# A change to a kernel

A Trainium2 kernel in raw Bass. Each change is traced through the code before it is run; then its result is given, and at the end why.

## The inputs

From the reference program:

~~~python
D_MODEL = 1024
BATCH = 1
SEQ = 256
DEPTH = 2
GRID_W = 64
CTX_LEN = 256
Q_BLOCK = 128
ROPE_BASE = 10000.0
EPS = 1e-6
MLA_HEADS = 8
MLA_NOPE = 64
MLA_ROPE = 32
MLA_QK = MLA_NOPE + MLA_ROPE
MLA_V = 64
MLA_Q_RANK = 384
MLA_KV_RANK = 256
GQA_HEADS = 8
GQA_KV_HEADS = 2
GQA_GROUP = GQA_HEADS // GQA_KV_HEADS
GQA_DIM = 64
FOUR_GROUPS = 4
FOUR_GROUP_DIM = 128
FOUR_WIDTH = FOUR_GROUPS * FOUR_GROUP_DIM
D_FF = 2816
CONV_W = 3
N_BRANCH = 3
KV_COLS = MLA_KV_RANK + MLA_ROPE + 2 * GQA_KV_HEADS * GQA_DIM
Q_COLS = MLA_Q_RANK + GQA_HEADS * GQA_DIM
FOUR_START = KV_COLS + Q_COLS
GATE_START = FOUR_START + FOUR_WIDTH
IN_COLS = GATE_START + N_BRANCH * D_MODEL
A_HEADS = 8
A_HEAD_DIM = 64
A_WIDTH = A_HEADS * A_HEAD_DIM
DILATED_PATTERNS = ((128, 1), (512, 4), (2048, 16))
A_HALF_STEPS = 64
A_BLOCK = 64
REL_BUCKETS = 32
REL_MAX_DISTANCE = 1024
B_HEADS = 4
B_KEY_DIM = 128
B_VAL_DIM = 256
B_K_WIDTH = B_HEADS * B_KEY_DIM
B_V_WIDTH = B_HEADS * B_VAL_DIM
CHUNK = 32
def setup_inputs(seed=0):
    out = dict(first_inputs(seed))
    for name, value in second_inputs(seed + 1).items():
        if name != "x":
            out[name + "_2"] = value
    return out
def setup_inputs(seed=0):
    import zlib
    import numpy as np
    out = dict(_drawn_inputs(seed))
    spreads = {}
    factors = {'ctx': 2.968,
     'b_mod': 3.808,
     'g_norm1': 8.0,
     'g_norm2': 6.056,
     'g_cq': 8.0,
     'g_ckv': 8.0,
     'g_qn_mla': 8.0,
     'g_kn_mla': 8.0,
     'g_qn_gqa': 8.0,
     'g_kn_gqa': 8.0,
     'conv_b': 8.0,
     'gla_gate_up_2': 2.674,
     'gla_gate_bias_2': 7.741,
     'gla_norm_2': 28.764,
     'hgrn_lower_bounds_2': 8.0,
     'hgrn_norm_2': 25.542,
     'rel_bias_2': 8.0}
    for name, (base, spread) in spreads.items():
        noise = np.random.default_rng([zlib.crc32(name.encode()), seed]).standard_normal(out[name].shape)
        drawn = base * np.exp(spread * noise) if base else spread * noise
        out[name] = __import__('jax').numpy.asarray(drawn.astype(out[name].dtype))
    for name, factor in factors.items():
        out[name] = (out[name] * factor).astype(out[name].dtype)
    return out
~~~

## The kernel

This version passes the check below. Parts that the changes do not touch are left out, as marked.

~~~python
from contextlib import ExitStack
import concourse.bass as bass
import numpy as np
from concourse import mybir
F32 = mybir.dt.float32
F32R = mybir.dt.float32r
U32 = mybir.dt.uint32
ALU = mybir.AluOpType
ACT = mybir.ActivationFunctionType
AX = mybir.AxisListType
P = 128
D = 1024
KD = D // P
SEQ = 256
# ... lines 15 to 36 left out
KM = MIX // P
AT_QA, AT_KA, AT_VA, AT_QB, AT_KB, AT_VB = 0, 512, 1024, 1536, 2048, 2560
AT_LR, AT_GATE_AB = 3584, 3616
C_HEADS, C_DIM = 12, 128
C_WIDTH = C_HEADS * C_DIM
GROUP = 2
C_GROUPS = C_HEADS // GROUP
CHUNK = 32
CHUNKS = SEQ // CHUNK
# ... lines 46 to 53 left out
COLS = 256
CHUNK8 = KD * COLS
DOWN_ROWS = (6, 6, 5, 5)
AFTER_DOWN = tuple(COLS * k for k in DOWN_ROWS[1:] + (KD,))
OUT_ROWS = 6
# ... lines 59 to 71 left out
class Units:
# ... lines 73 to 83 left out
    def made_now(self):
        return self.made if self.loop is None else self.loop[0] * self.loop[1] + self.made
# ... lines 86 to 93 left out
    def leave(self, times):
        _, events, per, made, reads = self.loop
# ... lines 96 to 99 left out
class Tally:
# ... lines 101 to 110 left out
    def leave(self, times):
        _, per, n = self.loop
# ... lines 113 to 117 left out
    def next(self, loads=1):
# ... lines 119 to 138 left out
def two_block_kernel(nc, a, out):
    ctx = ExitStack()
    with ctx:
# ... lines 142 to 160 left out
        RAW, SPLIT, ACTS, X = (sum(SIZES[:i]) for i in range(4))
# ... lines 162 to 173 left out
        def view(at, *shape):
            return shaped(rows(P, at, int(np.prod(shape))), shape)
# ... lines 176 to 223 left out
        xT = parts("x_turned", ACTS, KD, SEQ)
        sgT = view(ACTS + 4096, KM, SEQ)
        resets = view(ACTS + 7168, 512)
        ones = view(ACTS + 7680, P)
        tri = nc.alloc_sbuf_tensor_at("tri", [P, 2, P], U32, offset=arena_at + 4 * (ACTS + 7840))
# ... lines 229 to 235 stand in the diff
        qbT, kbT = view(X + 17920, 4, SEQ), view(X + 18944, 4, SEQ)
        vb = view(X + 19968, 2, D)
        gate_ab = view(X + 22016, 2, 4, SEQ)
        lrT = rows(2 * GATE_RANK, X + 24064, SEQ)
        up_sb = shaped(rows(2 * GATE_RANK, X + 16384, 2 * 512), (2, 512))
# ... lines 241 to 248 left out
        c_in = [view(X + 17920 + i * 3072, 6, 512) for i in range(2)]
        C_Q, C_K, C_G, C_V = 0, 1, 3, 5
# ... lines 251 to 256 left out
        gemm_done = sem("gemm_done")
        bank_read = [sem(f"bank_read{i}") for i in range(GEMM_BANKS)]
        dve_done, act_done = sem("dve_done"), sem("act_done")
# ... lines 260 to 275 left out
        d_ready, exps_ready = sem("d_ready"), sem("exps_ready")
# ... lines 277 to 289 left out
        def _(pe):
            u = Units()
            ring = Ring(landed)
            fine = Tally(fine_ready)
# ... lines 294 to 296 left out
            def weights(loads=1):
                s, v = ring.next(loads)
# ... lines 299 to 302 left out
            def split_weights(k, n, loads=1):
                ring.next(loads)
                p = fine.n % PAIRS
                pe.wait_ge(fine_ready, fine.next())
# ... lines 307 to 313 left out
            def end(mm):
                mm.then_inc(gemm_done, 1)
                u.event()
            def evacuated(reads=None):
                for b in range(GEMM_BANKS):
                    if u.reads[b]:
                        pe.wait_ge(bank_read[b], u.reads_now(b) if reads is None else reads[b])
# ... lines 321 to 636 left out
            def features():
                w = split_weights(KD, COLS)
                for j in range(2):
                    feature_product(w, KD, j * P, xT, SEQ)
            def tokens():
                w = split_weights(KD, COLS)
                for t in range(2):
                    token_product(xT, t, w, COLS)
            def scan_scores(d):
                e_run, e_q, e_last, e_k, span2, span3 = decay[d]
                older, newer = (0, 1) if d == 0 else (1, 0)
                tiles = [(h, t) for t in range(2) for h in range(GROUP)]
                seen_next(qe_ready)
                ps = begin()
                for j, (h, t) in enumerate(tiles):
                    c = h * SEQ + t * P
                    nc.tensor.matmul(ps[:, j * P:(j + 1) * P], e_k[:, c:c + P], e_q[:, c:c + P], start=True, stop=True,
                                     skip_group_check=True)
                seen_next(kd_ready)
                seen_next(qd_ready)
                for j, (h, t) in enumerate(tiles):
                    c = h * SEQ + t * P
                    for pair in range(2):
                        sk, tq = [CHUNK * (2 * pair + side) for side in (older, newer)]
                        nc.tensor.matmul(ps[sk:sk + CHUNK, j * P + tq:j * P + tq + CHUNK], e_last[:, c + sk:c + sk + CHUNK],
                                         e_run[:, c + tq:c + tq + CHUNK], start=True, stop=True, skip_group_check=True)
                seen_next(span2_ready)
                for j, (h, t) in enumerate(tiles):
                    c = h * SEQ + t * P
                    sk, tq = 64 * older, 64 * newer
                    mm = nc.tensor.matmul(ps[sk:sk + 64, j * P + tq:j * P + tq + 64], span2[:, c + sk:c + sk + 64],
                                          span2[:, c + tq:c + tq + 64], start=True, stop=True, skip_group_check=True)
                end(mm)
                seen_next(span3_ready)
                ps = begin()
                for h in range(GROUP):
                    sk, tq = [h * SEQ + P * side for side in (older, newer)]
                    mm = nc.tensor.matmul(ps[:, h * P:(h + 1) * P], span3[:, sk:sk + P], span3[:, tq:tq + P], start=True, stop=True)
                end(mm)
                return list(u.reads)
# ... lines 677 to 689 left out
            def scan_norm(V):
# ... lines 691 to 693 left out
                for h in range(GROUP):
# ... lines 695 to 699 left out
            def mixer_out(ys):
                for c in range(D // COLS):
                    for part in range(2):
                        w = split_weights(OUT_ROWS, COLS)
                        if c == 0:
                            seen_next(y_ready, 1 if part else ys - 1)
                        if part == 0:
                            accs = [begin() for _ in range(2)]
                        for t in range(2):
                            mm = token_rows(accs[t][:, 0:COLS], y2T, OUT_ROWS * part, t, w, OUT_ROWS, COLS, part == 0, part == 1)
                            if part == 1:
                                end(mm)
                        if part == 0:
# ... lines 713 to 716 left out
            for _ in range(4):
                features()
            for _ in range(2):
                tokens()
# ... lines 721 to 725 left out
            for _ in range(2):
                features()
            evacuated()
            filled = [0]
            def fill():
                features() if filled[0] < 4 else tokens()
                filled[0] += 1
            def turned_out(i):
                if i % HEADS == HEADS - 1:
                    evacuated()
# ... lines 736 to 741 left out
            for _ in range(2):
                features()
            for grp in range(2):
                for d in range(2):
                    scored = scan_scores(d)
                    if grp == 0:
                        features()
                if grp:
                    scan_norm(B_VAL)
                scan_out(B_VAL, vb[:, :, grp * 512:(grp + 1) * 512], pb[6:8], scored)
            scan_norm(B_VAL)
            mixer_out(2 + 2)
            turn_x(X_UPDATES + 1, X_UPDATES + 2)
# ... lines 755 to 775 stand in the diff
            u = Units()
            ring = Ring(landed)
            coarse = Tally(coarse_ready)
            done = Tally(act_done)
            seen = {s: Tally(s) for s in (x_done, h_ready, raw_ready, ssh_ready, max_done, pT_done, mid_ready, lng_ready,
# ... lines 781 to 787 left out
            def take():
                b = u.bank()
                act.wait_ge(gemm_done, u.event())
                return b, pb[b]
            def skip(n=1):
                for _ in range(n):
                    u.bank()
                    u.event()
            def read(ins, b):
                ins.then_inc(bank_read[b], 1)
            def step(ins):
                ins.then_inc(act_done, 1)
                done.next()
            def settle():
                act.wait_ge(act_done, done.now())
            def evacuated():
                for b in range(GEMM_BANKS):
                    if u.reads[b]:
                        act.wait_ge(bank_read[b], u.reads_now(b))
            def seen_next(s, by=1):
                act.wait_ge(s, seen[s].next(by))
# ... lines 809 to 818 stand in the diff
            def coarse_of(dst):
                b, ps = take()
                n = dst.shape[1] * dst.shape[2]
                nc.scalar.copy(dst, ps[:, 0:n].rearrange("p (k t) -> p k t", k=dst.shape[1])).then_inc(act_coarse, 1)
            mod_chunks = [0]
            def mod_chunk(last=False):
                if mod_chunks[0]:
                    skip()
                if not last:
                    ring.next()
                    skip()
                    mod_chunks[0] += 1
            def sqrt_table():
                step(nc.scalar.activation(small[:, 94:95], eps[:, 0:1], ACT.Sqrt))
            def squares_of_x(nt, updates=None):
                for t in range(nt):
                    if updates:
                        act.wait_ge(x_done, updates - nt + t + 1)
                    step(nc.scalar.activation(squares[:, t * D:(t + 1) * D], x_tok[:, t, :], ACT.Square, accum_out=small[:, t:t + 1]))
            def norm(l, second, nt, updates):
# ... lines 839 to 841 left out
                settle()
                nc.scalar.activation(small[:, 4:4 + nt], small[:, 0:nt], ACT.Sqrt, scale=1.0 / D,
                                     bias=eps[:, 0:1]).then_inc(roots_ready, 1)
                if l == second == 0:
                    split(CHUNK8)
                act.wait_ge(mod_ready, 1 if l == second == 0 else 2)
                before = seen[h_ready].n
                for t in range(nt):
# ... lines 850 to 852 left out
                    for k in range(4):
                        m = nc.scalar.activation(affine[:, t % 2, k, :], ps[:, k * P:(k + 1) * P], ACT.Identity,
                                                 scale=mod_gain[:, l, second, k, t // 2:t // 2 + 1],
                                                 bias=mod_t[:, l, 3 * KD * second + k, t // 2:t // 2 + 1])
                        if k < 3:
                            step(m)
                    read(m, b)
                    act.wait_ge(bank_read[b], u.reads_now(b))
                    settle()
                    nc.scalar.copy(hT[0][:, 0:4, t * P:(t + 1) * P], affine[:, t % 2, 0:4, :]).then_inc(h_coarse, 1)
                    skip()
                    if not second:
                        if t == nt - 1:
                            split(CHUNK8)
                        if t >= 1:
                            copy_out(proj[:, t - 1, 0:COLS], n=COLS)
                if not second:
                    copy_out(proj[:, nt - 1, 0:COLS], n=COLS)
                seen[h_ready].next(nt)
            def project(l):
                full = items_of(l)
                for c in range(COLS, AT_GATE, COLS):
                    n = min(COLS, AT_GATE - c)
                    if c + COLS < AT_GATE:
                        split(KD * min(COLS, AT_GATE - c - COLS))
                    for t in range(4):
                        m = n if t < full else min(n, KV_COLS - c)
                        if m > 0 and t % 2 == 0:
                            copy_out(proj[:, t, c:c + m], n=m)
                        elif m > 0:
                            skip()
            def latents(l):
# ... lines 885 to 899 left out
                for t in range(4):
                    b, ps = take()
                    for k in range(2):
                        mm = nc.scalar.activation(latkv[:, k, t * P:(t + 1) * P], ps[:, k * P:(k + 1) * P], ACT.Identity,
                                                  scale=cols[:, 2 * l, T_CKV + k:T_CKV + k + 1])
# ... lines 905 to 907 left out
            def heads_prep(l):
# ... lines 909 to 912 left out
                def roots_of(which, kind):
                    heads, d = (GQA_HEADS_OF[kind], GQA_DIM) if which else (HEADS, MLA_QK)
                    scale, e = (1.0 / d, 0) if kind == "k" else (1.0, 1 + which)
                    seen_next(ssh_ready)
                    nc.scalar.activation(small[:, 16 + 8 * which:16 + 8 * which + heads], small[:, 8 * which:8 * which + heads],
                                         ACT.Sqrt, scale=scale, bias=eps[:, e:e + 1]).then_inc(rsh_ready, 1)
                def turned_mla(kind, t):
                    for h0 in range(0, HEADS, 4):
                        dst = kT[:, h0:h0 + 4, t * P:(t + 1) * P] if kind == "k" else qT[t][:, 0, h0:h0 + 4, :]
# ... lines 922 to 968 left out
            def heads_loop(heads, p_sb, pT_sb, keys_of, s_in, fill, fills, after):
                made = []
                for i in range(heads + 2):
# ... lines 972 to 980 left out
                    if i >= 2:
# ... lines 982 to 984 left out
                        if i >= 4:
                            act.wait_ge(gemm_done, made[i - 4])
# ... lines 987 to 1026 left out
            def ffn_up(l):
                ns = items_of(l) // 2
                n = items_of(l) * P
                def middle(acc, j, c):
                    b, ps = take()
                    nc.scalar.activation(acc[:, j, 0:n], ps[:, 0:n], ACT.Identity,
                                         scale=cols[:, 2 * l, bass.ds(c + T_TAP1, 1)],
                                         bias=cols[:, 2 * l + 1, bass.ds(c + T_CONVB, 1)]).then_inc(conv_mid, 1)
                    return b, u.reads_now(b)
                def pair(f, used):
# ... lines 1037 to 1039 left out
                    split(CHUNK8)
                    for j, (b, v) in enumerate(taps):
                        act.wait_ge(bank_read[b], v)
                        nc.scalar.activation(conv_a[:, j, 0:n], conv_a[:, j, 0:n], ACT.Silu).then_inc(silu_done, 1)
# ... lines 1044 to 1057 left out
            def ffn_down(l):
                nt = items_of(l)
                with act.Fori(0, D // COLS) as i:
# ... lines 1061 to 1063 left out
                    for part in range(4):
                        split(AFTER_DOWN[part])
                        if part < 3:
                            u.event()
                    skip(nt)
# ... lines 1069 to 1071 left out
            copy_out(cols[:, C_SHEET, 0:2 * KD], n=2 * KD)
            evacuated()
            nc.scalar.activation(sil_c[:, :, :], cols[:, C_SHEET, 0:2 * KD].rearrange("p (s k) -> p k s", s=2),
                                 ACT.Silu).then_inc(silu_ready, 1)
            act.wait_ge(x_loaded, 32)
            squares_of_x(4)
            skip(FIRST_MOD)
            [ring.next() for _ in range(FIRST_MOD)]
            for s in range(C_SHEET):
                copy_out(cols[:, s, 0:SHEET_ROWS[s]], n=SHEET_ROWS[s])
            skip(FIRST_MOD // 2 + 1)
            updates = 0
            for l in range(DEPTH):
# ... lines 1085 to 1090 left out
                if l == 0:
                    mod_chunk(last=True)
                    skip()
                split(SLOT, 3)
# ... lines 1095 to 1098 left out
                norm(l, 1, items_of(l), updates)
                ffn_up(l)
                ffn_down(l)
                updates += 4 * items_of(l)
                seen[y_ready].next(KD)
            def turn_x():
# ... lines 1105 to 1119 stand in the diff
                read(nc.scalar.copy(sT[:, 1, d * GROUP:(d + 1) * GROUP, :],
                                    ps[:, 0:GROUP * P].rearrange("p (h t) -> p h t", h=GROUP)), b)
            exps = [0]
            def exponentials(d, unit):
                run, mid, last, inv = decay[d][0:4]
                seen_next(d_ready, 3)
                n = 5 * exps[0]
# ... lines 1127 to 1133 stand in the diff
                nc.scalar.activation(run, run, ACT.Exp, scale=unit).then_inc(exps_ready, 1)
            def scan_norm(banks, scale):
                seen_next(scan_read)
                act.wait_ge(y_ready, seen[y_ready].n)
                for j, ps in enumerate(banks):
                    step(nc.scalar.activation(osb[:, j * 512:(j + 1) * 512], ps[:, :], ACT.Copy, scale=scale))
                for j, ps in enumerate(banks):
                    m = nc.scalar.activation(osq[:, j * 512:(j + 1) * 512], ps[:, :], ACT.Square, scale=scale)
                    if j < len(banks) - 1:
                        step(m)
                m.then_inc(o_sq, 1)
            def scan_root(V):
                b, ps = take()
                read(nc.scalar.activation(rsd, ps[:, :], ACT.Sqrt, scale=1.0 / V, bias=eps[:, 3:4]), b)
                seen[y_ready].next()
            def mixer_out(following):
                for c in range(D // COLS):
                    if c > 0:
                        split(OUT_ROWS * COLS)
                    u.event()
                    if c < D // COLS - 1:
                        split(OUT_ROWS * COLS)
                    elif following:
                        split(following)
                    skip(2)
# ... lines 1159 to 1164 left out
            split(CHUNK8)
            copy_out(lrT, 2 * GATE_RANK, SEQ)
            for dst in (qaT, kaT):
                for c in range(2):
                    features(ACT.Copy, lambda j: dst[:, 2 * c + j, :])
            for c in range(2):
                tokens(va[:, :, c * COLS:(c + 1) * COLS])
            skip(2 * B_HEADS)
            for d in range(2):
                features(ACT.Silu, lambda j: sgT[:, 2 * d + j, :])
                if d:
                    seen_next(lng_ready)
                evacuated()
                step(nc.scalar.activation(zt.rearrange("p (h t) -> p h t", h=B_HEADS), gate_ab[:, d, :, :], ACT.Abs))
                settle()
                step(nc.scalar.activation(zt, zt, ACT.Exp, scale=-1.0))
                settle()
                nc.scalar.activation(zt, zt, ACT.Ln, bias=1.0).then_inc(abs_ready, 1)
            filled = [0]
            def fill():
                c = filled[0]
                filled[0] += 1
                if c < 2:
                    features(ACT.Copy, lambda j: qbT[:, 2 * c + j, :], scale=B_KEY ** -0.5)
                elif c < 4:
                    features(ACT.Copy, lambda j: kbT[:, 2 * (c - 2) + j, :])
                else:
                    tokens(vb[:, :, (c - 4) * COLS:(c - 3) * COLS])
            def turned_out(i):
                if i % HEADS == HEADS - 1:
                    skip()
            heads_loop(2 * HEADS, pr2, prT2, lambda i: SEQ, s_sb, fill, AB_FILLS, turned_out)
            for c in range(2, 4):
                features(ACT.Silu, lambda j: sgT[:, 2 * c + j, :])
            exponentials(0, 1.0 / 16.0)
            seen[y_ready].next(2)
            for grp in range(2):
                for d in range(2):
                    scan_scores(d)
                    if (grp, d) != (1, 1):
                        exponentials(1 - d, 1.0 / 16.0)
                    if grp == 0:
                        features(ACT.Silu, lambda j: sgT[:, 2 * (4 + d) + j, :], following=OUT_ROWS * COLS if d else CHUNK8)
                if grp == 1:
                    split(OUT_ROWS * COLS)
# ... lines 1210 to 1212 left out
            mixer_out(CHUNK8)
            layer_norm()
            act.wait_ge(lb_diff, 1)
            nc.scalar.activation(lbv[:, 1, :], lbv[:, 0, :], ACT.Sigmoid).then_inc(lb_ready, 1)
            turn_x()
            def input_half(g, which):
                return lambda j: c_in[g % 2][:, which, j * SEQ:(j + 1) * SEQ]
            def log_gates(g):
# ... lines 1221 to 1258 stand in the diff
        def _(dve):
            u = Units()
            done = Tally(dve_done)
            coarse = Tally(coarse_ready)
            slots = [0]
# ... lines 1264 to 1266 left out
            def take():
                b = u.bank()
                dve.wait_ge(gemm_done, u.event())
                return b, pb[b]
            def skip(n=1):
                for _ in range(n):
                    u.bank()
                    u.event()
            def read(ins, b):
                ins.then_inc(bank_read[b], 1)
            def step(ins):
                ins.then_inc(dve_done, 1)
                done.next()
            def settle():
                dve.wait_ge(dve_done, done.now())
            def link(ins):
                step(ins)
                settle()
            def evacuated():
                for b in range(GEMM_BANKS):
                    if u.reads[b]:
                        dve.wait_ge(bank_read[b], u.reads_now(b))
            def seen_next(s, by=1):
                dve.wait_ge(s, seen[s].next(by))
            def copy_out(dst, m=P, n=512):
                b, ps = take()
                read(nc.vector.tensor_copy(dst, ps[0:m, 0:n]), b)
            def fine(size):
                s, p = slots[0] % RING, coarse.n % PAIRS
                slots[0] += 1
                dve.wait_ge(coarse_ready, coarse.next())
                nc.vector.tensor_tensor(w_fi[:, p, 0:size], raw_w[:, s, 0:size], w_co[:, p, 0:size].bitcast(F32),
                                        ALU.subtract).then_inc(fine_ready, 1)
# ... lines 1300 to 1305 left out
            def split_here(parts, src):
                link(nc.vector.tensor_copy(parts[0], src))
# ... lines 1308 to 1311 left out
            def made(unit):
                dve.wait_ge(gemm_done, unit[1])
                return unit[0], pb[unit[0]]
            def mod_out(unit, l, c, n):
                b, ps = made(unit)
# ... lines 1317 to 1320 left out
                link(nc.vector.tensor_reduce(mod_t[:, l, at, :], strips, AX.X, ALU.add))
# ... lines 1322 to 1341 left out
            def norm(l, second, nt):
# ... lines 1343 to 1345 left out
                for t in range(nt):
                    if t >= 2:
                        dve.wait_ge(gemm_done, used[t - 2])
# ... lines 1349 to 1390 left out
            def latents(l):
# ... lines 1392 to 1408 left out
                for t in range(4):
                    if t >= 2:
                        dve.wait_ge(gemm_done, used[t - 2])
# ... lines 1412 to 1425 left out
            def heads_prep(l):
# ... lines 1427 to 1433 left out
                def finish(which, kind, t):
# ... lines 1435 to 1452 left out
                    if t < 2:
                        link(m)
                        half = rope.shape[3]
                        part = out[:, :, d - 2 * half:d].rearrange("p h (f e) -> p h f e", f=2)
# ... lines 1457 to 1476 left out
                chunk = None
                for s, (kind, t) in enumerate(tiles):
# ... lines 1479 to 1493 left out
                    if chunks:
                        mod_chunk(chunks[0])
                        chunk = chunks[1]
# ... lines 1497 to 1542 left out
            def merge(l):
                n = items_of(l) * P
                with dve.Fori(0, KD // 2) as i:
# ... lines 1546 to 1548 left out
                    for f in range(2):
# ... lines 1550 to 1558 left out
                        for br in range(3):
                            b, ps = take()
                            dve.wait_ge(bank_read[sigmoids[br][0]], sigmoids[br][1])
                            dst = tmp[:, br - 1, 0:n] if br else y
# ... lines 1563 to 1571 left out
            def add_to_x(use, t, c, s, b, ps, k):
                gates, pieces = gate_b[use], piece[use]
# ... lines 1574 to 1645 left out
            for j, e in enumerate((EPS, MLA_QK * EPS, GQA_DIM * EPS, LN_EPS)):
                step(nc.vector.memset(eps[:, j:j + 1], e))
            nc.vector.memset(small[:, 95:96], 0.0).then_inc(mid_ready, 1)
            skip()
            for c in range(FIRST_MOD):
                slots[0] += 1
                copy_out(first_rows[:, c * COLS:(c + 1) * COLS], MOD_ROWS, COLS)
            skip(C_SHEET)
            evacuated()
            for c in range(0, FIRST_MOD, 2):
                mod_out(later(), 0, c, 2)
            evacuated()
# ... lines 1658 to 1664 left out
            for l in range(DEPTH):
# ... lines 1666 to 1672 left out
                if l == 0:
                    mod_chunk(last=True)
                    copy_out(gate_rows, 2 * KD)
                    evacuated()
                    for layer, second in ((0, 1), (1, 0)):
                        step(gains(layer, second))
                    gains(1, 1).then_inc(mod_ready, 1)
                fine(SLOT)
# ... lines 1681 to 1690 left out
            step(nc.vector.memset(ones, 1.0))
            link(nc.vector.memset(resets, 1.0))
            step(nc.vector.memset(resets.rearrange("p (c t) -> p c t", t=CHUNK)[:, :, 0:1], 0.0))
# ... lines 1694 to 1697 left out
            def chunk(following=CHUNK8, units=2):
                fine(following)
                skip(units)
            scans = [0]
            def decays(d, g):
                run, mid, last = decay[d][0:3]
                scans[0] += 1
                if d == 0:
                    link(nc.vector.tensor_tensor_scan(run, resets, g, 0.0, ALU.mult, ALU.add))
                else:
                    link(nc.vector.tensor_tensor_scan(run[:, ::-1], resets, g[:, ::-1], 0.0, ALU.mult, ALU.add))
                rv, mv, lv = [v.rearrange("p (c t) -> p c t", t=CHUNK) for v in (run, mid, last)]
                ref, end = (CHUNK // 2 - 1, CHUNK - 1) if d == 0 else (CHUNK // 2, 0)
                shape = [P, GROUP * CHUNKS, CHUNK]
# ... lines 1712 to 1719 stand in the diff
                step(nc.vector.tensor_copy(near[:, :, 0:8:4], total[:, :, 1:6:4]))
                step(nc.vector.tensor_copy(near[:, :, 3:8:4], total[:, :, 2:7:4]))
                settle()
                nc.vector.tensor_tensor(far[:, :, 0:8:7], far[:, :, 1:7:5], total[:, :, 1:7:5], ALU.add).then_inc(d_ready, 1)
            def factors(d, scan, q, k):
                run, mid, last, inv, span2, _ = decay[d]
                dve.wait_ge(exps_ready, 5 * scan + 4)
                step(nc.vector.tensor_tensor(mid, mid, q, ALU.mult))
                nc.vector.tensor_tensor(inv, inv, k, ALU.mult).then_inc(qe_ready, 1)
                near = spans[d][:, 0, :].rearrange("p (a c) -> p a c", c=4)
                for src, half in ((last, d), (run, 1 - d)):
                    seen_next(kd_ready if src is last else qd_ready)
                    o, i = [v.rearrange("p (a c t) -> p a c t", c=4, t=CHUNK)[:, :, 2 * half:2 * half + 2, :] for v in (span2, src)]
                    by = near[:, :, 2 * half:2 * half + 2].rearrange("p a (c o) -> p a c o", o=1).to_broadcast([P, 2 * GROUP, 2, CHUNK])
                    m = nc.vector.tensor_tensor(o, i, by, ALU.mult)
                    if src is last:
                        step(m)
                m.then_inc(span2_ready, 1)
            masked = []
            def scan_scores(d):
                b, ps = take()
                if masked:
                    dve.wait_ge(bank_read[masked[-1][0]], masked[-1][1])
                masked.append((b, u.reads_now(b)))
                mask = tri[:, d, :].rearrange("p (o t) -> p o t", o=1).to_broadcast([P, 2 * GROUP, P])
                read(nc.vector.copy_predicated(sT[:, 0, :, :], mask, ps[:, :].rearrange("p (k t) -> p k t", k=2 * GROUP)), b)
                made(later())
            def roots():
                b = u.bank()
                u.event()
                return b, u.reads_now(b)
            def scan_norm(V, f0, gain0, gates, root):
                nv = V // P
                units = GROUP * nv
                dve.wait_ge(bank_read[root[0]], root[1])
                link(nc.vector.reciprocal(rsd, rsd))
                rb = rsd.rearrange("p (h t) -> p h t", h=GROUP)
                ov = osb[:, 0:units * SEQ].rearrange("p (h v t) -> p h v t", h=GROUP, v=nv)
                for vh in range(nv):
                    step(nc.vector.tensor_tensor(ov[:, :, vh, :], ov[:, :, vh, :], rb, ALU.mult))
                settle()
                for un in range(units):
                    o = osb[:, un * SEQ:(un + 1) * SEQ]
                    step(nc.vector.scalar_tensor_tensor(out=o, in0=o, scalar=cols[:, 4, gain0 + un:gain0 + un + 1],
                                                        in1=gates[:, un, :], op0=ALU.mult, op1=ALU.mult))
                settle()
                split_here([v[:, f0:f0 + units, :] for v in y2T],
                           osb[:, 0:units * SEQ].rearrange("p (f t) -> p f t", f=units)).then_inc(y_ready, 1)
            def mixer_out(following):
                for c in range(D // COLS):
                    if c > 0:
                        fine(OUT_ROWS * COLS)
                    u.event()
                    if c < D // COLS - 1:
                        fine(OUT_ROWS * COLS)
                    elif following:
                        fine(following)
# ... lines 1777 to 1781 left out
                    if c % 2 == 1:
                        evacuated()
                        for t in range(2):
                            at, half = 16 + 12 * t + 6 * (c // 2), slice((c - 1) * COLS, (c + 1) * COLS)
                            step(nc.vector.bn_stats(small[:, at:at + 6], x_tok[:, t, half]))
            def layer_norm(l):
                settle()
                dve.wait_ge(ln_loaded, 32 * (l + 1))
                for t in range(2):
                    nc.vector.bn_aggr(small[:, 72 + 2 * t:74 + 2 * t], small[:, 16 + 12 * t:28 + 12 * t]).then_inc(ln_root, 1)
                    seen_next(roots_ready)
                    link(nc.vector.reciprocal(small[:, 82 + t:83 + t], small[:, 80 + t:81 + t]))
                    xs = x_tok[:, t, :]
                    link(nc.vector.tensor_scalar(xs, xs, small[:, 72 + 2 * t:73 + 2 * t], small[:, 82 + t:83 + t],
                                                 ALU.subtract, ALU.mult))
                    link(nc.vector.tensor_tensor(xs, xs, lnb[:, 0, :], ALU.mult))
                    nc.vector.tensor_tensor(xs, xs, lnb[:, 1, :], ALU.add).then_inc(x_done, 1)
            turn_x()
            chunk(units=1)
            for _ in range(6):
                chunk()
# ... lines 1803 to 1807 left out
            for d in range(2):
                chunk()
# ... lines 1810 to 1814 left out
            def turned_out(i):
                if i % HEADS < HEADS - 1:
                    return
                at = slice(i // HEADS * P, (i // HEADS + 1) * P)
                b, ps = take()
                read(nc.vector.tensor_tensor(ya, ps[:, :].rearrange("p (k t) -> p k t", k=4), sgT[:, 0:4, at], ALU.mult), b)
                dve.wait_ge(bank_read[b], u.reads_now(b))
# ... lines 1822 to 1828 stand in the diff
            for _ in range(2):
                chunk()
            def flat(v):
                return v.rearrange("p h t -> p (h t)")
            def heads_of(v, scan):
                grp = scan // 2
                return flat(v[:, 2 * grp:2 * grp + 2, :])
            def ab_norm(grp, root):
                scan_norm(B_VAL, 4 + 4 * grp, T_GLA + 4 * grp, sgT[:, 4 + 4 * grp:8 + 4 * grp, :], root)
# ... lines 1838 to 1841 left out
            for scan in range(4):
# ... lines 1843 to 1845 left out
                scan_scores(d)
                if scan == 3:
                    fine(OUT_ROWS * COLS)
                    ab_norm(0, roots())
# ... lines 1850 to 1853 left out
                if grp == 0:
                    chunk(OUT_ROWS * COLS if d else CHUNK8)
            root = roots()
            ab_norm(1, root)
            mixer_out(CHUNK8)
# ... lines 1859 to 1862 left out
            link(nc.vector.tensor_scalar(lbv[:, 2, :], lbv[:, 1, :], -1.0, 1.0, ALU.mult, ALU.add))
            turn_x()
            def forget(g):
                c = c_in[g % 2]
                evacuated()
                for d in range(2):
                    for h in range(GROUP):
                        hd, at = GROUP * g + h, slice(h * SEQ, (h + 1) * SEQ)
                        step(nc.vector.tensor_scalar(c[:, C_G + d, at], c[:, C_K + d, at], lbv[:, 2, hd:hd + 1],
                                                     lbv[:, 1, hd:hd + 1], ALU.mult, ALU.add))
                    settle()
                    nc.vector.tensor_scalar(c[:, C_K + d, :], c[:, C_G + d, :], -1.0, 1.0, ALU.mult, ALU.add).then_inc(f_ready, 1)
            def c_decays(g, d):
                dve.wait_ge(gate_ready, 2 * g + d + 1)
                decays(d, c_in[g % 2][:, C_G + d, :])
            def c_factors(g, d):
                factors(d, 4 + 2 * g + d, c_in[g % 2][:, C_Q, :], c_in[g % 2][:, C_K + d, :])
            def c_norm(g, root):
                scan_norm(C_DIM, 2 * g, T_HGRN + 2 * g, sgT[:, 2 * (g % 2):2 * (g % 2) + 2, :], root)
# ... lines 1882 to 1918 stand in the diff
        def _(pool):
            loads = [0]
            def load(dst, src):
                pool.dma_start(dst, src).then_inc(loaded, 16)
                loads[0] += 1
            def rows(sheet, at, ap, n):
                load(sheets[at:at + n, sheet, :], ap.rearrange("(k p) -> k p", p=P))
# ... lines 1926 to 1939 left out
            load(onehot_sb, a["c_onehot"])
            load(rel_sb, a["rel_bias_2"])
            load(lncount_sb, a["c_lncount"])
            load(dft_d[:, :, :], a["c_dft_d"].rearrange("p (s n) -> p s n", s=2))
            load(rope_m[:, :, :, :], a["c_rope_m"].rearrange("(t p) (s n) -> p t s n", p=P, s=2))
            load(rope_g[:, :, :, :], a["c_rope_g"].rearrange("(t p) (s n) -> p t s n", p=P, s=2))
            for l in range(DEPTH):
                for at, name, n in ((0, "g_qn_mla", 96), (96, "g_kn_mla", 96), (192, "g_qn_gqa", 64), (256, "g_kn_gqa", 64)):
                    load(g_rows[:, l, at:at + n], row_bcast(a[name], l * n, n))
            assert loads[0] == OTHER_LOADS, loads
            updates = 0
            heads = 0
            for l in range(DEPTH):
# ... lines 1953 to 1958 left out
                pool.wait_ge(gemm_done, projected[l])
# ... lines 1960 to 1968 left out
                def gates(use):
# ... lines 1970 to 1973 left out
                gates(0)
# ... lines 1975 to 1981 left out
                def fine(f):
                    nc.gpsimd.tensor_tensor(mid(mT_parts[1], f), mid(mT, f), mid(mT_parts[0], f).bitcast(F32),
                                            ALU.subtract).then_inc(m_done, 1)
# ... lines 1985 to 2009 left out
            def scan(d, q, k):
                run, _, last, _, _, span3 = decay[d]
                pool.wait_ge(exps_ready, 5 * n_scans[0] + 2)
                nc.gpsimd.tensor_tensor(last, last, k, ALU.mult).then_inc(kd_ready, 1)
                pool.wait_ge(exps_ready, 5 * n_scans[0] + 5)
                nc.gpsimd.tensor_tensor(run, run, q, ALU.mult).then_inc(qd_ready, 1)
                n_scans[0] += 1
                far = spans[d][:, 1, :].rearrange("p (h c) -> p h c", h=GROUP)
# ... lines 2018 to 2037 left out
        def _(sp):
            n = [0]
            kinds = {"mm": gemm_done, "fine": fine_ready}
            def load(pieces):
                if n[0] >= RING:
                    kind, v = slot_release[n[0] - RING]
                    sp.wait_ge(kinds[kind], v)
                fill(n[0] % RING, pieces)
                n[0] += 1
# ... lines 2047 to 2052 left out
            def stream(times, slots, pieces_of):
                first = n[0]
                for j in range(slots):
                    load(pieces_of(0, j))
# ... lines 2057 to 2063 left out
            def chunks(w, start, end):
                for c in range(start, end, COLS):
                    load([w[:, :, c:min(c + COLS, end)]])
            w_mod = [kview(a["w_mod"][l]) for l in range(DEPTH)]
            chunks(w_mod[0], 0, FIRST_MOD * COLS)
            for l in range(DEPTH):
# ... lines 2070 to 2084 left out
                load([w_o[:, 0:3, 0:COLS], w_o[:, 3:6, 0:COLS], w_o[:, 6:8, 0:COLS]])
# ... lines 2086 to 2088 left out
                for j in range(2):
                    at = times * 2 * COLS + j * D_FF
                    load([w_up[:, :, at:at + COLS]])
                rows = np.cumsum((0,) + DOWN_ROWS).tolist()
                stream(D // COLS, 4, lambda i, j: [w_down[:, rows[j]:rows[j + 1], bass.ds(i * COLS, COLS)]])
            def out_weights(w):
                for c in range(0, D, COLS):
                    for part in range(2):
                        load([w[:, OUT_ROWS * part:OUT_ROWS * (part + 1), c:c + COLS]])
            w_ab = kview(a["w_in_ab_2"][0])
            load([w_ab[:, :, AT_LR:AT_LR + P]])
            chunks(w_ab, AT_QA, AT_QB)
            chunks(w_ab, AT_GATE_AB, AT_GATE_AB + A_WIDTH)
            chunks(w_ab, AT_QB, AT_LR)
# ... lines 2103 to 2112 stand in the diff
    f = np.float32
    tok = np.arange(SEQ)
    ang = 2 * np.pi * np.outer(tok, tok) / SEQ
    norm = 1.0 / np.sqrt(SEQ * P)
    dft_l = np.concatenate([np.cos(ang), np.sin(ang)], 1) * norm
    lane = np.arange(P)
# ... lines 2119 to 2163 left out
~~~

## The check

Each version is built for the chip and then run in the instruction-level simulator with its race detector on. The run must end, and the outputs must be finite and agree with the reference within bounds. A version can fail by a data race, a semaphore race, a deadlock, NaN or inf, wrong values, a read of memory that it has not written, or a refusal by the build. The simulator fills memory that was never written with NaN and refuses most reads of bytes that still belong to an earlier tile.

## Change 1, to the kernel above

~~~diff
--- before.py
+++ after.py
@@ -229,7 +229,8 @@
         y2T = parts("mixed", X, KM, SEQ)
         decay = [[view(X + 6144 + (6 * d + j) * 512, 512) for j in range(6)] for d in range(2)]
         sT = view(X + 12288, 2, 2 * GROUP, P)
-        spans = [view(X + 13312 + d * 2 * GROUP * CHUNKS, 2, GROUP * CHUNKS) for d in range(2)]
+        totals, spans = [[view(X + 13312 + (2 * e + d) * 2 * GROUP * CHUNKS, 2, GROUP * CHUNKS) for d in range(2)]
+                         for e in range(2)]
         osb = view(X + 15360, D)
         osq = view(X + 16384, D)
         rsd = view(X + 17408, 512)
@@ -755,21 +756,24 @@
             for _ in range(3):
                 features()
             tokens()
-            features()
+            for _ in range(3):
+                features()
             for g in range(C_GROUPS):
                 v = c_in[g % 2][:, C_V, :].rearrange("p (t n) -> p t n", t=2)
-                more = g + 1 < C_GROUPS
+                more, gates = g + 1 < C_GROUPS, g + 2 < C_GROUPS
                 for d in range(2):
                     scored = scan_scores(d)
-                    if more:
-                        features()
+                if more:
+                    features()
                 scan_out(C_DIM, v, [pb[6 + g % 2]], scored)
                 if more:
-                    features()
+                    tokens()
                 scan_norm(C_DIM)
                 if more:
-                    tokens()
                     features()
+                if gates:
+                    for _ in range(2):
+                        features()
             mixer_out(C_GROUPS)
         @block.scalar
         def _(act):
@@ -809,10 +813,10 @@
             def copy_out(dst, m=P, n=512):
                 b, ps = take()
                 read(nc.scalar.copy(dst, ps[0:m, 0:n]), b)
-            def split(size, loads=1):
+            def split(size, loads=1, ahead=0):
                 s, v = ring.next(loads)
                 act.wait_ge(landed[s], v)
-                act.wait_ge(gemm_done, u.made_now())
+                act.wait_ge(gemm_done, u.made_now() + ahead)
                 p = coarse.n % PAIRS
                 nc.scalar.copy(w_co[:, p, 0:size], raw_w[:, s, 0:size]).then_inc(coarse_ready, 1)
                 coarse.next()
@@ -1105,15 +1109,19 @@
                 for t in range(2):
                     for half in range(2):
                         coarse_of(xT[0][:, 4 * half:4 * half + 4, t * P:(t + 1) * P])
-            def features(func, dst, scale=1.0, following=CHUNK8):
-                split(following)
+            def features_out(func, dst, scale=1.0):
                 for j in range(2):
                     b, ps = take()
                     read(nc.scalar.activation(dst(j), ps[:, 0:SEQ], func, scale=scale), b)
+            def features(func, dst, scale=1.0, following=CHUNK8):
+                split(following)
+                features_out(func, dst, scale)
+            def tokens_out(dst):
+                for t in range(2):
+                    copy_out(dst[:, t, :], n=COLS)
             def tokens(dst):
                 split(CHUNK8)
-                for t in range(2):
-                    copy_out(dst[:, t, :], n=COLS)
+                tokens_out(dst)
             def scan_scores(d):
                 skip()
                 b, ps = take()
@@ -1127,7 +1135,7 @@
                 exps[0] += 1
                 nc.scalar.activation(inv, mid, ACT.Exp, scale=-unit).then_inc(exps_ready, 1)
                 nc.scalar.activation(last, last, ACT.Exp, scale=unit).then_inc(exps_ready, 1)
-                nc.scalar.activation(spans[d], spans[d], ACT.Exp, scale=unit).then_inc(exps_ready, 1)
+                nc.scalar.activation(spans[d], totals[d], ACT.Exp, scale=unit).then_inc(exps_ready, 1)
                 act.wait_ge(exps_ready, n + 1)
                 nc.scalar.activation(mid, mid, ACT.Exp, scale=unit).then_inc(exps_ready, 1)
                 act.wait_ge(exps_ready, n + 3)
@@ -1221,38 +1229,44 @@
                 for d in range(2):
                     seen_next(f_ready)
                     nc.scalar.activation(c_in[g % 2][:, C_G + d, :], c_in[g % 2][:, C_G + d, :], ACT.Ln).then_inc(gate_ready, 1)
-            def out_gate(g, following=CHUNK8):
-                features(ACT.Silu, lambda j: sgT[:, 2 * (g % 2) + j, :], following=following)
+            def out_gate(g):
+                return lambda j: sgT[:, 2 * (g % 2) + j, :]
             def values(g):
-                tokens(c_in[g % 2][:, C_V, :].rearrange("p (t n) -> p t n", t=2))
+                return c_in[g % 2][:, C_V, :].rearrange("p (t n) -> p t n", t=2)
             for d in range(2):
                 features(ACT.Sigmoid, input_half(0, C_K + d))
             features(ACT.Silu, input_half(0, C_Q))
             log_gates(0)
-            values(0)
-            out_gate(0)
+            tokens(values(0))
             exponentials(0, 1.0)
             exponentials(1, 1.0)
+            features(ACT.Silu, out_gate(0))
+            for d in range(2):
+                features(ACT.Sigmoid, input_half(1, C_K + d))
+            log_gates(1)
             for g in range(C_GROUPS):
-                more = g + 1 < C_GROUPS
-                scan_scores(0)
+                more, gates = g + 1 < C_GROUPS, g + 2 < C_GROUPS
+                for d in range(2):
+                    scan_scores(d)
                 if more:
-                    features(ACT.Sigmoid, input_half(g + 1, C_K))
-                scan_scores(1)
-                if more:
-                    features(ACT.Sigmoid, input_half(g + 1, C_K + 1))
+                    split(CHUNK8)
+                    split(CHUNK8, ahead=2)
+                    features_out(ACT.Silu, input_half(g + 1, C_Q))
+                    exponentials(0, 1.0)
+                    exponentials(1, 1.0)
                 else:
                     split(OUT_ROWS * COLS)
                 scan_norm([pb[6 + g % 2]], C_DIM ** -0.5)
                 if more:
-                    features(ACT.Silu, input_half(g + 1, C_Q))
+                    tokens_out(values(g + 1))
+                    split(CHUNK8 if gates else OUT_ROWS * COLS)
                 scan_root(C_DIM)
                 if more:
-                    values(g + 1)
-                    log_gates(g + 1)
-                    exponentials(0, 1.0)
-                    out_gate(g + 1, CHUNK8 if g + 2 < C_GROUPS else OUT_ROWS * COLS)
-                    exponentials(1, 1.0)
+                    features_out(ACT.Silu, out_gate(g + 1))
+                if gates:
+                    for d in range(2):
+                        features(ACT.Sigmoid, input_half(g + 2, C_K + d))
+                    log_gates(g + 2)
             mixer_out(None)
             layer_norm()
         @block.vector
@@ -1712,8 +1726,7 @@
                 nc.vector.tensor_tensor(lv, rv[:, :, end:end + 1].to_broadcast(shape), rv, ALU.subtract).then_inc(d_ready, 1)
                 nc.vector.tensor_tensor(mv, rv, rv[:, :, ref:ref + 1].to_broadcast(shape), ALU.subtract).then_inc(d_ready, 1)
                 total = rv[:, :, end].rearrange("p (h c) -> p h c", h=GROUP)
-                near, far = [spans[d][:, k, :].rearrange("p (h c) -> p h c", h=GROUP) for k in range(2)]
-                step(nc.vector.memset(spans[d], 0.0))
+                near, far = [totals[d][:, k, :].rearrange("p (h c) -> p h c", h=GROUP) for k in range(2)]
                 settle()
                 step(nc.vector.tensor_tensor(far[:, :, 1:7:5], total[:, :, 2:6:3], total[:, :, 3:5], ALU.add))
                 step(nc.vector.tensor_copy(far[:, :, 2:6:3], total[:, :, 3:5]))
@@ -1822,7 +1835,10 @@
                 split_here([v[:, 0:4, at] for v in y2T], ya).then_inc(y_ready, 1)
             heads_loop(2 * HEADS, lambda i: SEQ, lambda i: oa[:, i // HEADS, i % HEADS * 64:i % HEADS * 64 + 64],
                        lambda i: biasH[:, i // HEADS, i % HEADS, ::-1], chunk, AB_FILLS, turned_out)
-            link(nc.vector.memset(sT[:, 0, :, :], 0.0))
+            step(nc.vector.memset(sT[:, 0, :, :], 0.0))
+            for d in range(2):
+                step(nc.vector.memset(totals[d], 0.0))
+            settle()
             dve.wait_ge(lng_ready, 2)
             dve.wait_ge(tri_loaded, 16)
             settle()
@@ -1882,37 +1898,41 @@
             for _ in range(2):
                 chunk()
             forget(0)
-            for _ in range(3):
-                chunk()
-            evacuated()
+            chunk()
             c_decays(0, 0)
+            chunk()
             c_decays(0, 1)
             c_factors(0, 0)
             c_factors(0, 1)
+            for _ in range(3):
+                chunk()
+            forget(1)
             for g in range(C_GROUPS):
-                more = g + 1 < C_GROUPS
-                scan_scores(0)
+                more, gates = g + 1 < C_GROUPS, g + 2 < C_GROUPS
+                for d in range(2):
+                    scan_scores(d)
                 if more:
-                    chunk()
-                scan_scores(1)
-                if more:
+                    c_decays(g + 1, 0)
                     fine(CHUNK8)
+                    c_decays(g + 1, 1)
                     skip(2)
                     fine(CHUNK8)
-                    forget(g + 1)
+                    evacuated()
+                    c_factors(g + 1, 0)
+                    c_factors(g + 1, 1)
                     skip(2)
                     root = roots()
-                    chunk()
-                    c_decays(g + 1, 0)
-                    c_decays(g + 1, 1)
-                    c_norm(g, root)
-                    evacuated()
-                    chunk(CHUNK8 if g + 2 < C_GROUPS else OUT_ROWS * COLS)
-                    c_factors(g + 1, 0)
-                    c_factors(g + 1, 1)
+                    fine(CHUNK8 if gates else OUT_ROWS * COLS)
                 else:
                     fine(OUT_ROWS * COLS)
-                    c_norm(g, roots())
+                    root = roots()
+                c_norm(g, root)
+                if more:
+                    skip(2)
+                if gates:
+                    for _ in range(2):
+                        chunk()
+                    forget(g + 2)
             mixer_out(None)
             layer_norm(1)
         @block.gpsimd
@@ -2103,10 +2123,13 @@
             chunks(w_ab, AT_GATE_AB + A_WIDTH, AT_GATE_AB + MIX)
             out_weights(kview(a["w_out_ab_2"][0]))
             w_c = kview(a["w_in_c_2"][0])
+            early, late = (1, 2), (0, 3, 4)
+            order = [(part, 0) for part in early]
             for g in range(C_GROUPS):
-                for part in (1, 2, 0, 3, 4):
-                    at = part * C_WIDTH + g * COLS
-                    load([w_c[:, :, at:at + COLS]])
+                order += [(part, g) for part in late] + [(part, g + 1) for part in early if g + 1 < C_GROUPS]
+            for part, g in order:
+                at = part * C_WIDTH + g * COLS
+                load([w_c[:, :, at:at + COLS]])
             out_weights(kview(a["w_out_c_2"][0]))
             assert n[0] == len(slot_release), (n[0], len(slot_release))
 def constants():
~~~

### Trace

1. The diff, hunk by hunk.
 - Views: `totals` at X+13312 and X+13344, `spans` at X+13376 and X+13408, each `[P, 2, 16]` (32 words).
 - PE: group g now runs both scores, features, `scan_out`, tokens, `scan_norm`, features, then two more features if `gates`. Three features follow tokens before the loop.
 - ACT: `split` gains `ahead`; `features` and `tokens` are cut into split and `_out` parts; the exponential goes `totals[d]` to `spans[d]`; the group loop is reordered.
 - DVE: `decays` writes `totals` and no longer clears them; two memsets of `totals`, one for each d, follow the heads loop; the group loop is reordered and one `evacuated()` before it is gone.
 - SP: the `w_c` load order changes.

2. Do weights arrive in the order PE uses them? With `early, late = (1, 2), (0, 3, 4)` the order is (1,0),(2,0),(0,0),(3,0),(4,0),(1,1),(2,1),(0,1),(3,1),(4,1),(1,2),(2,2) and so on. PE before the loop: three features (K, K, Q of group 0), tokens (V), three features (gate 0, K1, K1). In trip 0: Q1, V1 as tokens, gate 1, then K2, K2. These agree. There are 12/2 = 6 groups, so the count is 2 + 18 + 10 = 30 loads, the old 6 × 5. Trip 4 has no `gates` and uses Q5, V5 and gate 5; trip 5 uses none. The assertion on `slot_release` keeps its count.

3. Do ACT and DVE split the same chunks? Name them W0..W29, W0 being split by `mixer_out(CHUNK8)`. ACT: W1, W2, W3 in three features, W4 in `tokens(values(0))`, then W5, W6, W7. Trip 0: W8, W9 by the two direct splits, W10 after `tokens_out`, W11 and W12 in the K2 features. DVE: chunks give W1, W2, then W3, W4, then W5 to W7; trip 0 has `fine` for W8, W9, W10 and chunks for W11, W12. In trip 4 both take V5, gate 5 and an `OUT_ROWS * COLS` piece; in trip 5 both take a second such piece. Sizes and counts agree.

4. Can a split overwrite a w_co pair still in use? `PAIRS` is on a left-out line; the code stays one chunk ahead, which fits two. W8 replaces W6 (K1), whose units ACT has counted. W9 replaces W7 (Q1), whose two units are not counted yet, so a plain `made_now()` would be too small. `split(CHUNK8, ahead=2)` adds them, and PE issues exactly Q1's two units after the four score units. `fine` for W9 waits on `coarse_ready`, so w_fi is covered too. W10 replaces W8 after `tokens_out` counted V1. Trip 5's split replaces gate 5, counted in trip 4.

5. Do unit counters agree? Per full trip PE: 4 (scores), 2 (Q), 2 (V), 1 (root), 2 (gate), 4 (K). ACT: two `scan_scores`, `features_out`, `tokens_out`, `scan_root`, `features_out`, two `features`: the same. DVE: scores, `skip(2)`, `skip(2)`, `roots()`, `skip(2)`, two `chunk()`: the same. The body of `scan_out` is left out; on PE it stays between `scan_scores` and `scan_norm`, and DVE has no matching call in either version.

6. Does the order deadlock? ACT waiting for Q1 needs PE's Q1, which needs `fine` of W7, issued before the loop. DVE's `c_decays(g + 1, 0)` needs `gate_ready` 2(g+1)+1. `log_gates(1)` stands before trip 0, and `log_gates(g + 2)` ends each trip. DVE's `fine` for W8 needs an ACT split placed before the exponentials. ACT's `exponentials(1, 1.0)` needs `c_decays(g + 1, 1)`, after only that `fine`. DVE's `fine` for W9 needs Q1's matmuls, and `evacuated()` needs ACT's `features_out`, which is ahead of the exponentials. ACT's `scan_norm` needs `scan_out`, which waits on score reads and on Q1 having been issued. No cycle appears.

7. May `decays` for g+1 overwrite decay[d] so early? It comes after both DVE `scan_scores`, each ending in `made(later())`, a wait for the second score unit. PE reached that unit only after `seen_next(span3_ready)`, so Pool and PE are finished with decay[d] of group g. `scan_out` is given `v` and `scored`, no decay buffer.

8. c_in is used two groups ahead. ACT writes C_K of g+2 into `c_in[g % 2]`. Its readers are `inv * k` on DVE and `last * k` on Pool, signalled by `qe_ready` and `kd_ready`, which PE waited for before units ACT then took. C_G of g+2 is written by DVE after its own `c_decays(g, ...)`. C_Q and C_V of g+1 replace those of g-1; Pool's `run * q` is covered by `qd_ready`, and `scan_out(g-1)` by ACT's `seen_next(scan_read)`. c_in[1] spans X+20992 to X+24064, over `vb` and `gate_ab`. Both are dead after the earlier scans, and `lrT` starts at X+24064.

9. The removed `evacuated()` also ordered DVE's read of C_Q of group 0 after ACT's Silu write. Is it now unordered? `factors` begins with `dve.wait_ge(exps_ready, 5 * scan + 4)`, and those increments come from ACT instructions issued after `features(ACT.Silu, input_half(0, C_Q))`. The Trainium skill's PSUM page gives ScalarE's queue as strict FIFO, though strict FIFO alone does not state visibility of an earlier write. Another chain closes it: the mid exponential is issued only after `act.wait_ge(exps_ready, n + 1)` and so waits for a completed later ACT instruction. Pool's printed `run * q` has only `exps_ready` between it and the write. In the loop `evacuated()` stands before `c_factors`. This is the thinnest ordering in the change.

10. Are the zeros in `totals` lasting? `near` writes 0, 4, 3, 7 and `far` writes 1, 6, 2, 5, 0, 7, the same slots for both directions. The exponential now writes `spans`, so near 1, 2, 5, 6 and far 3, 4 stay zero, giving exp(0) = 1 as before. The memsets are settled before the later decays. Is `totals[d]` rewritten while ACT reads it? The read is the third increment of its scan and `factors` waited for the fourth before the next `decays` of that d.

11. Is `spans[d]` overwritten by ACT while Pool or DVE reads it? Their last reads precede `span3_ready` and `span2_ready`, and ACT's `take()` in `scan_scores(d)` waits for the second score unit. The views end at X+13440, with `osb` at X+15360; `sT` ends at X+13312. Left-out views in that gap cannot be checked; the memsets of `totals` stand beside the one of `sT`, after the heads loop.

12. sT, osb, rsd and sgT. `copy_predicated` for d=1 waits on `masked[-1]`; `scored` is taken after both directions, so `scan_out` waits for all four reads. ACT's `scan_norm` waits on `y_ready` for group g-1 before writing osb, and `out_gate(g + 1)`, which replaces the gates of g-1, comes later still.

13. Weighing: counts, weight order, pair reuse, semaphore values and buffer lifetimes all close. The riskiest access is the early write of w_co for W9, closed by `u.made_now() + ahead`; next is C_Q of group 0, held by `exps_ready`. The forecast is a pass, with some doubt for the left-out views and that thin ordering.

Verdict before the run: it passes the check (chance of passing: 82 in 100).

### Result

The version passed the check. It also gave the right result on a Trainium2 chip.

## Why change 1 passed

A near version failed with a data race:

~~~text
RaceCondition: Single-core race (core 0)
READ(region3) without proper synchronization with prior op WRITE(region3) which is Activation instruction #1045, but this READ is only synchronized with Activation instructions through #1044.
Prior Instruction I-12681 : ACT Activation wait:S[gemm_done]>=796 out=[dt.float32@region3_set+18944:[[24576, 128], [1, 256]]] in=[dt.float32@bank1_set:[[512, 128], [1, 256]], 0, 1, 0] func=ActivationFunctionType.Sigmoid  update:S[bank_read1]++1
[cut]
~~~

From that version to this one:

~~~diff
--- before.py
+++ after.py
@@ -1928,4 +1928,6 @@
                     root = roots()
                 c_norm(g, root)
+                if more:
+                    skip(2)
                 if gates:
                     for _ in range(2):
~~~

The easiest place to break is DVE's count of units that only ACT reads. `forget(g + 2)` begins with `evacuated()`, which waits for `u.reads_now(b)` on each bank; that count covers ACT's Sigmoid writes into `c_in` only if DVE has counted every earlier read.

In a full trip PE and ACT make 15 units: 4 scores, 2 for Q, 2 for V, 1 root, 2 gate, 4 for the next K halves. DVE counts the gate pair in `if more: skip(2)` after `c_norm(g, root)`.

The near version lacks exactly that line. DVE then counts 13, so the wait in `forget(g + 2)` can be met before the last two Sigmoid reads. The message fits: the prior writer is an ACT Sigmoid with `update:S[bank_read1]++1`, while the read is synchronized only through #1044, not #1045. The reader is not named; it is likely the `tensor_scalar` in `forget` that reads `C_K + d`.

The rule comes from the code, where PE, ACT and DVE each keep their own `Units`, and the race from the message. Here PE's `features()`, ACT's `features_out(ACT.Silu, out_gate(g + 1))` and DVE's `skip(2)` agree. No printed run tests the other orderings one by one.

The trace in hindsight. The forecast was right. Step 5 decided it: it counts the third `skip(2)` of the trip, the one after `c_norm`, and finds DVE equal to PE and ACT. It does not say what a short count would break, the `evacuated()` in `forget`, and step 8 treats only overwrites of `c_in`, not DVE's read of the fresh Sigmoid output.

Step 6 is false in "`log_gates(g + 2)` ends each trip": it stands under `if gates:`, so in trips 0 to 3 of six. Its argument survives, since groups 2 to 5 are all covered.

Step 11 rested on Pool's left-out lines, step 4 on the unprinted `PAIRS`, step 5 on the unprinted `scan_out`. The result settles step 9's doubt about `C_Q` of group 0 and step 11's about left-out views for the runs made.

To carry over. When units are reordered between engines that keep separate counters, recount per trip every unit an engine merely skips, and follow the total into the next bank-read wait that guards data another engine wrote.
